# A change to a kernel

A Trainium2 kernel in Tile. Each change is traced through the code before it is run; then its result is given, and at the end why.

## The inputs

From the reference program:

~~~python
D_MODEL = 2048
BATCH = 1
SEQ = 512
DEPTH = 1
MIX_WIDTH = D_MODEL
ATTN_WIDTH = MIX_WIDTH // 2
LRU_WIDTH = MIX_WIDTH - ATTN_WIDTH
HEAD_DIM = 64
N_Q_HEADS = ATTN_WIDTH // HEAD_DIM
N_KV_HEADS = 4
Q_PER_KV = N_Q_HEADS // N_KV_HEADS
WINDOW = 128
BLOCK = 128
ROPE_THETA = 10000.0
LRU_BLOCK = 64
N_LRU_BLOCKS = LRU_WIDTH // LRU_BLOCK
CONV_WIDTH = 4
CONV_PAD_LEFT = 2
CONV_PAD_RIGHT = CONV_WIDTH - 1 - CONV_PAD_LEFT
LRU_C = 8.0
PEER_HEADS = 8
PEER_QDIM = 256
PEER_HALF = PEER_QDIM // 2
N_KEYS = 128
N_EXPERTS = N_KEYS * N_KEYS
PEER_TOPK = 16
PEER_CHUNK = 128
EPS = 1e-6
NEG = -1e30
Q_COLS = N_Q_HEADS * HEAD_DIM
KV_COLS = N_KV_HEADS * HEAD_DIM
IN_COLS = Q_COLS + 2 * KV_COLS + 2 * LRU_WIDTH
kernel_name = "hymba_swa_rglru_peer_encoder"
~~~

The reference program's inputs, by name, type and shape:

~~~text
x: float32 [1, 512, 2048]
g_mix: float32 [1, 2048]
w_in: float32 [1, 2048, 3584]
sink: float32 [1, 16]
conv_w: float32 [1, 4, 1024]
conv_b: float32 [1, 1024]
fwd_wa: float32 [1, 16, 64, 64]
fwd_ba: float32 [1, 1024]
fwd_wx: float32 [1, 16, 64, 64]
fwd_bx: float32 [1, 1024]
fwd_lam: float32 [1, 1024]
bwd_wa: float32 [1, 16, 64, 64]
bwd_ba: float32 [1, 1024]
bwd_wx: float32 [1, 16, 64, 64]
bwd_bx: float32 [1, 1024]
bwd_lam: float32 [1, 1024]
g_attn_out: float32 [1, 1024]
g_lru_out: float32 [1, 1024]
w_out: float32 [1, 2048, 2048]
g_ffn: float32 [1, 2048]
w_pq: float32 [1, 2048, 2048]
sub_k1: float32 [1, 8, 128, 128]
sub_k2: float32 [1, 8, 128, 128]
u_emb: float32 [1, 16384, 2048]
v_emb: float32 [1, 16384, 2048]
g_final: float32 [2048]
~~~

## The kernel

This version passes the check below. Parts that the changes do not touch are left out, as marked.

~~~python
from contextlib import ExitStack
import numpy as np
import concourse.bass as bass
import concourse.tile as tile
from concourse import mybir
from concourse._compat import with_exitstack
F32 = mybir.dt.float32
F32R = mybir.dt.float32r
I32 = mybir.dt.int32
U32 = mybir.dt.uint32
AF = mybir.ActivationFunctionType
ALU = mybir.AluOpType
AX = mybir.AxisListType
PSUM = bass.MemoryType.PSUM
DRAM = bass.MemoryType.DRAM
S = 512
D = 2048
KD = D // 128
NT = S // 128
# ... lines 20 to 24 left out
NH = 8
TOPK = 16
NSLOT = NH * TOPK
# ... lines 28 to 32 left out
NBA = 32
NBB = 16
NB1 = NBA + NBB
TD = DW - NB1
TB = 28
NTB = TD // TB
PR = 8
NP = NBLK // PR
LEAD = 1
# ... lines 42 to 47 stand in the diff
C_CB = 48
C_BA = 56
C_BX = 72
C_LAM = 88
C_GA = 104
C_GB = 112
NCOL = 120
def stage_plan():
# ... lines 56 to 62 stand in the diff
    for n in range(len(G_STEPS)):
        if n == 2:
            tasks += [("lists", 2)]
# ... lines 66 to 80 stand in the diff
            t = tasks.pop(0)
            if t[0] == "g":
                cost, arg = ((1.37, 2.2, 1.22), (2.06, 0.6, 1.22))[t[1] % 2], t[1]
            elif t[0] == "pre":
# ... lines 85 to 100 stand in the diff
        hooks.append(cur)
    nbg = -(-len(hooks) // 4)
    hooks += [[] for _ in range(4 * nbg - len(hooks))]
    lead0 = nbg + N_TRANS
    done, runs, order = lead0, [], [("u", b) for b in range(lead0)]
    order += [("w", b) for b in range(PR + LEAD)]
    for g in range(NP - 1):
        b0 = (g + 1) * PR
        r = NBLK - done if g == NP - 2 else min(max(3, b0 + PR + LEAD - done), NBLK - done)
        todo, run = list(range(b0 + LEAD, b0 + PR)), []
        if g:
            order.append(("w", b0))
        for i in range(r):
# ... lines 114 to 116 left out
            run.append(now)
            order += [("w", b) for b in now] + [("u", done + i)]
        assert not todo or todo == [NBLK - 1]
        order += [("w", b) for b in todo]
        done += r
        runs.append(run)
    seen, spilled = [], set()
    for kind, b in order:
        if kind == "u":
            seen.append(b)
        elif b < seen[-1] - 1:
            spilled.add(b)
    return hooks, lead0, runs, spilled
@with_exitstack
def tile_encoder(
    ctx: ExitStack,
    tc: tile.TileContext,
    x: bass.AP,
    xt: bass.AP,
    cols: bass.AP,
    w1: bass.AP,
    w2: bass.AP,
    gw: bass.AP,
    sink: bass.AP,
    w_out: bass.AP,
    w_pq: bass.AP,
    sk: bass.AP,
    u_t: bass.AP,
    u_emb: bass.AP,
    v_emb: bass.AP,
    v_t: bass.AP,
    g_ffn: bass.AP,
    g_final: bass.AP,
    ident: bass.AP,
    iota: bass.AP,
    rope: bass.AP,
    mask: bass.AP,
    out: bass.AP,
):
    nc = tc.nc
    V, A, P, T = nc.vector, nc.scalar, nc.gpsimd, nc.tensor
    def pool(name, bufs=1, side="left", **kw):
        es = ExitStack()
        p = es.enter_context(tc.tile_pool(name=name, bufs=bufs, side=side, reuse_waits="tile", **kw))
# ... lines 161 to 163 left out
    hooks, lead0, runs, spilled = stage_plan()
    const, _ = pool("const")
    rawp, _ = pool("raw", bufs=3)
    hip, _ = pool("hi", bufs=2)
    lop, _ = pool("lo", bufs=2)
    stat, _ = pool("stat", bufs=2)
    psA = ctx.enter_context(tc.tile_pool(name="psA", bufs=4, space=PSUM))
    psB = ctx.enter_context(tc.tile_pool(name="psB", bufs=2, space=PSUM))
    psC = ctx.enter_context(tc.tile_pool(name="psC", bufs=2, space=PSUM))
    dram = ctx.enter_context(tc.tile_pool(name="dram", bufs=1, space=DRAM))
# ... lines 174 to 180 stand in the diff
    eps_sb = const.tile([128, 1], F32, name="eps_sb")
    cols_sb = const.tile([128, NCOL], F32, name="cols_sb")
    def col(c):
        return cols_sb[:, c:c + 1]
    srcs = []
    w1_order = [0, 2]
    for ct in range(2, 8):
        w1_order += [2 * ct - 3, 2 * ct]
    w1_order += [13, 15]
    for i in w1_order:
        srcs.append((w1[i], "p k c -> p (k c)"))
    for c in (2, 0, 1):
        for kq in range(4):
            srcs.append((w2[c, kq], "p k c -> p (k c)"))
    for half in (1, 0):
        for c in range(4):
            for kq in range(2):
                srcs.append((w_out[c, 2 * half + kq], "p k c -> p (k c)"))
    for c in range(4):
        for kq in range(4):
            srcs.append((w_pq[c, kq], "p k c -> p (k c)"))
# ... lines 202 to 217 left out
    st = {"next": 0, "split": 0, "xp": None, "defer": False}
# ... lines 219 to 221 left out
    def load(i):
# ... lines 223 to 225 left out
        raw = rawp.tile([128, D], F32, tag="raw", name="raw")
# ... lines 227 to 231 left out
    def split(i):
        load(i)
        raw = raws.pop(i)
        if i < N3 and i % 3 == 2:
            hi = st["xp"].tile([128, D], F32R, tag="hi", name="hi")
            lo = st["xp"].tile([128, D], F32R, tag="lo", name="lo")
        else:
            hi = hip.tile([128, D], F32R, tag="hi", name="hi")
            lo = lop.tile([128, D], F32R, tag="lo", name="lo")
        A.copy(hi, raw)
        pend_lo.append((P if i in on_pool else None if i in on_both else V, lo, raw, hi))
# ... lines 243 to 247 left out
    def flush_lo():
        while pend_lo:
            e, lo, raw, hi = pend_lo.pop(0)
            for en, c in ((e, slice(0, D)),) if e else ((V, slice(0, D // 2)), (P, slice(D // 2, D))):
                en.tensor_tensor(lo[:, c], raw[:, c], hi.bitcast(F32)[:, c], op=ALU.subtract)
            if st["defer"]:
                load(st["split"] + 2)
    def ahead(n):
        while st["split"] < min(st["next"] + n, len(srcs)):
            split(st["split"])
            st["split"] += 1
    def take(n=2):
        ahead(min(n, N3 - st["next"]) if st["next"] + 2 < N3 else min(n, 2))
        i = st["next"]
        st["next"] += 1
        return parts.pop(i)
# ... lines 264 to 267 left out
    def rstd_of(ssq, n, w=1):
        r = stat.tile([128, w], F32, tag=f"rstd{w}", name="rstd")
        A.activation(out=r, in_=ssq, func=AF.Sqrt, scale=1.0 / n, bias=eps_sb)
        V.reciprocal(out=r, in_=r)
# ... lines 272 to 276 left out
    xsp, xs_close = pool("xs", bufs=4, side="right")
# ... lines 278 to 281 left out
    rstd = const.tile([128, NT], F32, name="rstd")
    rstd8 = const.tile([128, NT], F32, name="rstd8")
    rstdb = const.tile([128, NT], F32, name="rstdb")
    rstda = const.tile([128, NT], F32, name="rstda")
    sums = const.tile([128, 2, NB1], F32, name="sums")
# ... lines 287 to 297 left out
    P.dma_start(out=id_sb, in_=ident)
# ... lines 299 to 307 left out
    P.memset(ones, 1.0)
    V.tensor_scalar(out=nl, in0=lam, scalar1=-1.0, scalar2=None, op0=ALU.mult)
    V.tensor_tensor(sg, lam, nl, op=ALU.min)
    A.activation(out=sg, in_=sg, func=AF.Sigmoid)
    V.tensor_scalar(out=hb, in0=cols_sb[:, C_BA:C_BA + 32], scalar1=0.5, scalar2=None, op0=ALU.mult)
    V.tensor_scalar(out=t1, in0=sg, scalar1=-1.0, scalar2=2.0, op0=ALU.mult, op1=ALU.add)
    V.reciprocal(out=t1, in_=t1)
    V.tensor_tensor(t1, t1, sg, op=ALU.mult)
    V.tensor_tensor(t2, t1, t1, op=ALU.mult)
    V.tensor_scalar(out=sp2, in0=t2, scalar1=1.0 / 17, scalar2=None, op0=ALU.mult)
    for n in (15, 13, 11, 9, 7, 5, 3):
        V.scalar_tensor_tensor(out=sp2, in0=sp2, scalar=1.0 / n, in1=t2, op0=ALU.add, op1=ALU.mult)
    V.scalar_tensor_tensor(out=sp2, in0=sp2, scalar=1.0, in1=t1, op0=ALU.add, op1=ALU.mult)
    V.tensor_scalar(out=nl, in0=nl, scalar1=0.0, scalar2=None, op0=ALU.max)
    V.scalar_tensor_tensor(out=sp2, in0=sp2, scalar=2.0, in1=nl, op0=ALU.mult, op1=ALU.add)
    V.tensor_scalar(out=sp2, in0=sp2, scalar1=2.0, scalar2=None, op0=ALU.mult)
    V.tensor_scalar(out=sp4, in0=sp2, scalar1=-2.0, scalar2=None, op0=ALU.mult)
# ... lines 325 to 339 left out
    for tt in range(NT):
        raw = xsp.tile([128, D], F32, tag="xs", name="xs")
        nc.sync.dma_start(out=raw, in_=x[tt * 128:(tt + 1) * 128, :])
        A.activation(out=raw, in_=raw, func=AF.Square, accum_out=ssq[:, tt:tt + 1])
# ... lines 344 to 347 left out
    V.tensor_scalar(out=rstd8, in0=r4, scalar1=HD ** -0.5, scalar2=None, op0=ALU.mult)
    xs_close()
    V.memset(sums, 0.0)
    V.tensor_reduce(out=sums[:, 0, 0:NBA], in_=id_sb.rearrange("p (q t) -> p t q", q=4), op=ALU.add, axis=AX.X)
    V.tensor_reduce(out=sums[:, 1, NBA:NB1], in_=id_sb.rearrange("p (q t) -> p t q", q=8), op=ALU.add, axis=AX.X)
    V.tensor_reduce(out=pick8, in_=id_sb.rearrange("p (q t) -> p q t", q=8), op=ALU.add, axis=AX.X)
# ... lines 354 to 364 left out
        P.dma_start(out=t[0:64, :, 0:64], in_=gw[ct, 0:64])
        P.dma_start(out=t[64:128, :, 64:128], in_=gw[ct, 64:128])
# ... lines 367 to 369 left out
    for tt in range(NT):
        rb = lru2.tile([128, 128], F32, tag="rb", name="rb", bufs=NT)
        V.tensor_scalar(out=rb, in0=id_sb, scalar1=0.0, scalar2=rstd[:, tt:tt + 1], op0=ALU.mult, op1=ALU.add)
# ... lines 373 to 384 left out
        V.tensor_scalar(out=cv, in0=xrp[:, 0:S], scalar1=col(C_CW + ct), scalar2=col(C_CB + ct),
                        op0=ALU.mult, op1=ALU.add)
# ... lines 387 to 393 left out
            p = psA.tile([128, S], F32, tag="A", name=f"ps_gate{g}")
# ... lines 395 to 444 left out
        V.tensor_tensor(h, q[0][0], q[1][0], op=ALU.add)
        hs[ct] = h
    def lru_gelu(ct):
        A.activation(out=gls[ct], in_=gls[ct], func=AF.Gelu_apprx_tanh)
    def lru_out(ct):
        y, gl = hs.pop(ct), gls.pop(ct)
        V.tensor_tensor(y, y, gl, op=ALU.mult)
# ... lines 452 to 457 left out
        A.activation(out=ylh[:, ct, :], in_=y, func=AF.Copy, scale=col(C_GB + ct))
        V.scalar_tensor_tensor(out=yll[:, ct, :], in0=y, scalar=col(C_GB + ct),
                               in1=ylh[:, ct, :].bitcast(F32), op0=ALU.mult, op1=ALU.subtract)
    def gate_in(ct, ps):
        gl = lru2.tile([128, S], F32, tag="gl", name="gl", bufs=2)
        V.tensor_tensor(gl, ps, rbc, op=ALU.mult)
        gls[ct] = gl
    w01 = [take(2), take(2)]
    ps_0, ps_1 = [psA.tile([128, S], F32, tag="A", name="ps_cm") for _ in range(2)]
# ... lines 467 to 472 left out
    for tt in range(NT):
# ... lines 474 to 505 left out
        for kq in range(c_units):
# ... lines 507 to 529 left out
    for tt in range(NT):
# ... lines 531 to 547 left out
    P.dma_start(out=rope_sb, in_=rope)
    P.dma_start(out=mask_sb, in_=mask)
    P.dma_start(out=sink_sb, in_=sink.to_broadcast([128, NQ]))
    def do_rope(src, nh, tt, dst):
# ... lines 552 to 554 left out
        x1, x2 = s4[:, :, 0, :], s4[:, :, 1, :]
        a = rop.tile([128, nh, 32], F32, tag="ra", name="ra")
        b = rop.tile([128, nh, 32], F32, tag="rb", name="rb")
        V.tensor_tensor(a, x1, bc(0), op=ALU.mult)
        P.tensor_tensor(b, x2, bc(1), op=ALU.mult)
# ... lines 560 to 562 left out
        V.tensor_tensor(a2, x2, bc(0), op=ALU.mult)
        P.tensor_tensor(b2, x1, bc(1), op=ALU.mult)
# ... lines 565 to 572 left out
        A.activation(out=s[:, 0:256], in_=ps[:, 0:256], func=AF.Copy, scale=rstd[:, tt:tt + 1])
        A.activation(out=vt[:, tt, :], in_=ps[:, 256:512], func=AF.Copy, scale=rstd[:, tt:tt + 1])
# ... lines 575 to 582 left out
        A.activation(out=s, in_=ps, func=AF.Copy, scale=rstd8[:, tt:tt + 1])
# ... lines 584 to 589 left out
    _, ps = next(gen)
# ... lines 591 to 594 left out
        for kq, ps in gen:
# ... lines 596 to 601 left out
    ps_l0 = [psA.tile([128, 512], F32, tag="A", name=f"ps_l{tt}") for tt in range(NT)]
# ... lines 603 to 606 left out
        for tt in range(NT):
# ... lines 608 to 616 left out
    x20p, _ = pool("x20")
# ... lines 618 to 621 left out
    x2 = [x20p.tile([128, D], F32, name="x2_0")]
    for tt in (3, 2, 1):
        x2.insert(1, x2p.tile([128, D], F32, name=f"x2_{tt}"))
    yah = yta.tile([128, 8, S], F32R, name="yah")
    yal = yta.tile([128, 8, S], F32R, name="yal")
    for tt in range(NT):
        P.dma_start(out=x2[tt], in_=x[tt * 128:(tt + 1) * 128, :])
# ... lines 629 to 645 left out
        V.tensor_reduce(out=m, in_=s[:, :, 0:nk], op=ALU.max, axis=AX.X)
        V.tensor_tensor(m, m, skv, op=ALU.max)
        V.tensor_tensor(es, skv, m, op=ALU.subtract)
        V.tensor_scalar(out=m, in0=m, scalar1=-1.0, scalar2=None, op0=ALU.mult)
        return dict(n=n, pr=pr, s=s, m=m, es=es, k0=k0, nk=nk)
    def att_exp(f):
        s, m, es, nk = f["s"], f["m"], f["es"], f["nk"]
        den = att.tile([128, 2], F32, tag="den", name="den", bufs=4)
        A.activation(out=es, in_=es, func=AF.Exp)
        for hh in range(2):
            A.activation(out=s[:, hh, 0:nk], in_=s[:, hh, 0:nk], func=AF.Exp, bias=m[:, hh:hh + 1],
                         accum_out=den[:, hh:hh + 1])
        f["den"] = den
    def att_tr(f):
# ... lines 660 to 662 left out
        for hh in range(2):
# ... lines 664 to 668 left out
            f["p"].append(p)
    def att_pv(f):
# ... lines 671 to 677 left out
        V.tensor_tensor(den, den, es, op=ALU.add)
        V.reciprocal(out=den, in_=den)
        if pr == 0:
            y_cur[n] = att1.tile([128, 8, 2, HD], F32, tag="ya", name="y_att")
        V.tensor_tensor(y_cur[n][:, pr], ps[:, 0:128].rearrange("p (a b) -> p a b", a=2),
                        den.unsqueeze(2).to_broadcast([128, 2, HD]), op=ALU.mult)
    def att_out(n):
        y = y_cur.pop(n).rearrange("p a b c -> p (a b c)")
        for q in range(2):
            jk = att1.tile([128, 512], F32, tag="jk", name="jk")
            A.activation(out=jk, in_=y[:, q * 512:(q + 1) * 512], func=AF.Square, accum_out=ssqh[:, n, q:q + 1])
        return n, y
    def att_yt(n, y, q):
# ... lines 691 to 694 left out
        V.tensor_tensor(yt, pt.rearrange("p (j t) -> p j t", j=4),
                        cols_sb[:, C_GA + 4 * q:C_GA + 4 * q + 4].unsqueeze(2).to_broadcast([128, 4, 128]),
                        op=ALU.mult)
        d = (slice(None), slice(4 * q, 4 * q + 4), slice(n * 128, (n + 1) * 128))
        A.copy(yah[d], yt)
        V.tensor_tensor(yal[d], yt, yah[d].bitcast(F32), op=ALU.subtract)
    def att_gen():
        prev = []
        outs = []
        for n in range(NT):
            for pr in range(8):
                f = att_scores(n, pr)
                prev.append(f)
                yield
# ... lines 709 to 711 left out
                yield
                if len(prev) > 3:
                    g = prev.pop(0)
# ... lines 715 to 718 left out
                yield
                while outs:
                    att_yt(*outs.pop(0))
                    yield
        att_pv(prev[0])
        att_tr(prev[1])
        yield
        att_tr(prev[2])
        att_pv(prev[1])
        yield
        att_pv(prev[2])
        o = att_out(NT - 1)
        yield
        att_yt(*o, 0)
        yield
        att_yt(*o, 1)
    def add_tile0(c, tt, p, r):
        d = x2[tt][:, c * 512:(c + 1) * 512]
        V.scalar_tensor_tensor(out=d, in0=p, scalar=r[:, tt:tt + 1], in1=d, op0=ALU.mult, op1=ALU.add)
    ag = att_gen()
    for c in range(4):
        ps = ps_l0 if c == 0 else [psA.tile([128, 512], F32, tag="A", name=f"ps_l{tt}") for tt in range(NT)]
        for kq in range(2):
            if c == 0 and kq == 0:
                continue
            hi, lo = take()
            for kk in range(4):
                k = 4 * kq + kk
                cc = slice(kk * 512, (kk + 1) * 512)
                for tt in range(NT):
                    d = slice(tt * 128, (tt + 1) * 128)
# ... lines 750 to 752 left out
                    next(ag, None)
    for _ in ag:
        pass
    V.tensor_reduce(out=ssqa, in_=ssqh, op=ALU.add, axis=AX.X)
    ra4 = rstd_of(ssqa, 1024, NT)
# ... lines 758 to 762 left out
    xnp, _ = pool("xn", side="right")
    H1 = xnp.tile([128, KD, DW], F32R, name="H1")
    L1 = xnp.tile([128, KD, DW], F32R, name="L1")
    uap, _ = pool("ua", bufs=3, side="right")
    gbp, gb_close = pool("gb", side="right")
    gbc = gbp.tile([128, D], F32, name="gbc")
    P.dma_start(out=gbc, in_=g_ffn.to_broadcast([128, D]))
    sq4 = gbp.tile([128, NT, 4], F32, name="sq4")
    jk4 = gbp.tile([128, 512], F32, name="jk4")
    def sq_piece(c, tt):
        A.activation(out=jk4, in_=x2[tt][:, c * 512:(c + 1) * 512], func=AF.Square, accum_out=sq4[:, tt, c:c + 1])
    def add_tile(c, tt, p, r):
        d = x2[tt][:, c * 512:(c + 1) * 512]
        V.scalar_tensor_tensor(out=d, in0=p, scalar=r[:, tt:tt + 1], in1=d, op0=ALU.mult, op1=ALU.add)
        sq_piece(c, tt)
    def norm_tile(tt):
        xn = gbp.tile([128, D], F32, tag="xn", name="xn", bufs=3)
        sq = stat.tile([128, 1], F32, tag="sqx", name="sqx")
        V.tensor_reduce(out=sq, in_=sq4[:, tt, :], op=ALU.add, axis=AX.X)
        r = rstd_of(sq, D)
        if tt:
            A.dma_start(out=x2d[(tt - 1) * 128:tt * 128, :], in_=x2[tt])
        h0, h1 = slice(0, 1024), slice(1024, 2048)
        V.scalar_tensor_tensor(out=xn[:, h0], in0=x2[tt][:, h0], scalar=r, in1=gbc[:, h0],
                               op0=ALU.mult, op1=ALU.mult)
# ... lines 788 to 797 stand in the diff
            for j in range(4):
                T.transpose(pt[:, j * 128:(j + 1) * 128], xn[:, (4 * q + j) * 128:(4 * q + j + 1) * 128], id_sb)
            if tt == 0:
                hd, ld = H0[:, 4 * q:4 * q + 4, :], L0[:, 4 * q:4 * q + 4, :]
            else:
                d = slice((tt - 1) * 128, tt * 128)
                hd, ld = H1[:, 4 * q:4 * q + 4, d], L1[:, 4 * q:4 * q + 4, d]
            p3 = pt.rearrange("p (j t) -> p j t", j=4)
            A.copy(hd, p3)
            V.tensor_tensor(ld, p3, hd.bitcast(F32), op=ALU.subtract)
    def mm_z(tt, w, kq):
        d = slice(tt * 128, (tt + 1) * 128)
        for kk in range(4):
            k, cc = 4 * kq + kk, slice(kk * 512, (kk + 1) * 512)
# ... lines 812 to 815 left out
    for c in range(3):
        for kq, ps in piece(2, xsl(yah), xsl(yal)):
# ... lines 818 to 820 left out
        for tt in range(NT):
            add_tile(c, tt, ps[tt], rstda)
    wz.append(take(1))
    order = (1, 2, 3, 0)
    ps_z = {}
    for tt, p, tag in ((1, psB, "B"), (2, psB, "B"), (0, psA, "A"), (3, psA, "A")):
        ps_z[tt] = p.tile([128, 512], F32, tag=tag, name=f"ps_z{tt}")
    mm_z(1, wz[0], 0)
    mm_z(2, wz[0], 0)
    mm_z(1, wz[1], 1)
# ... lines 831 to 836 stand in the diff
    ahead(1)
    xnt_tile(2, xn2)
    mm_z(3, wz[1], 1)
    late = {2: (3, add_norm(3))}
    mm_z(0, wz[1], 1)
    late[3] = (0, add_norm(0))
    yta_close()
    x2_close()
    lst, _ = pool("lst")
    idx1 = lst.tile([128, NB1], I32, name="idx1")
    gate1 = lst.tile([128, NB1], F32, name="gate1")
    lst2, lst2_close = pool("lst2")
    h0p, h0_close = pool("h0")
    idx = lst.tile([128, NSLOT], I32, name="idx")
    gate0 = lst.tile([128, NSLOT], F32, name="gate0")
    ef = lst2.tile([128, NSLOT], F32, name="ef")
    io_sb = lst2.tile([128, 128], F32, name="io_sb")
    P.dma_start(out=io_sb, in_=iota)
    rep1 = lst2.tile([128, 128], F32, name="rep1")
# ... lines 856 to 859 left out
    i1f = lst2.tile([128, NT, NSLOT], F32, name="i1f")
    i2f = lst2.tile([128, NT, NSLOT], F32, name="i2f")
    gts = lst2.tile([128, NT, NSLOT], F32, name="gts")
    H0 = h0p.tile([128, KD, 128], F32R, name="H0")
    L0 = h0p.tile([128, KD, 128], F32R, name="L0")
    def piece_hook(tt):
        if tt in late:
            xnt_tile(*late.pop(tt))
    def xh_of(t0, t1):
        return lambda k, tt: t0[:, k, :] if tt == 0 else t1[:, k, (tt - 1) * 128:tt * 128]
    pieces0 = piece(4, xh_of(H0, H1), xh_of(L0, L1), order)
    next(pieces0)
    gb_close()
    xnp, _ = pool("xn0", side="right")
    gat, _ = pool("gat", bufs=4, side="right")
    rt1, rt1_close = pool("rt1")
    rt2, rt2_close = pool("rt2", bufs=2)
    sk_sb = rt1.tile([128, 16, 128], F32, name="sk_sb")
    P.dma_start(out=sk_sb, in_=sk)
    io16 = io_sb[:, 0:16].unsqueeze(1).to_broadcast([128, 32, 16])
# ... lines 880 to 895 left out
    def route_tr():
        if queue:
            c, tt, q = queue.pop(0)
            qt = rt1.tile([128, 4, 128], F32, tag="qt", name="qt")
            transposes(q, 4, qt)
            cur["sc"] = (c, tt, qt)
    def route_sc():
        if "sc" in cur:
            c, tt, qt = cur.pop("sc")
# ... lines 905 to 907 left out
            sc = rt2.tile([128, 4, 128], F32, tag="sc", name="sc", bufs=1)
            A.copy(sc.rearrange("p a b -> p (a b)"), ps)
# ... lines 910 to 912 left out
            top16([(sc[:, j, :], tv[:, j, :], ti[:, j, :]) for j in range(4)])
            V.tensor_copy(tf, ti)
            cur["pair"] = (c, tt, tv, tf)
    def route_pair():
        if "pair" not in cur:
            return
        c, tt, tv, tf = cur.pop("pair")
        v4 = tv.rearrange("p (h s) k -> p h s k", s=2)
        V.tensor_tensor(cand[:, :, 0:64].rearrange("p h (a b) -> p h a b", a=4),
                        v4[:, :, 0, 0:4].unsqueeze(3).to_broadcast([128, 2, 4, 16]),
                        v4[:, :, 1, :].unsqueeze(2).to_broadcast([128, 2, 4, 16]), op=ALU.add)
        V.tensor_tensor(cand[:, :, 64:112].rearrange("p h (b a) -> p h b a", b=3)[:, :, :, 0:12],
                        v4[:, :, 0, 4:16].unsqueeze(2).to_broadcast([128, 2, 3, 12]),
                        v4[:, :, 1, 0:3].unsqueeze(3).to_broadcast([128, 2, 3, 12]), op=ALU.add)
        pos = rt2.tile([128, 2, 16], U32, tag="pos", name="pos")
        h0 = 2 * c * 16
        top16([(cand[:, h, :], gts[:, tt, h0 + 16 * h:h0 + 16 * h + 16], pos[:, h, :]) for h in range(2)])
# ... lines 930 to 933 left out
        V.tensor_scalar(out=pa[:, 0, :], in0=pos2, scalar1=4, scalar2=None, op0=ALU.logical_shift_right)
        V.tensor_scalar(out=pa[:, 1, :], in0=pos2, scalar1=15, scalar2=None, op0=ALU.bitwise_and)
        V.tensor_copy(pf, pa)
        V.scalar_tensor_tensor(out=ab[:, 2, :], in0=pf[:, 1, :], scalar=4.0, in1=pf[:, 0, :],
                               op0=ALU.add, op1=ALU.subtract)
        V.scalar_tensor_tensor(out=ab[:, 0, :], in0=pf[:, 0, :], scalar=3.5, in1=ab[:, 2, :],
                               op0=ALU.is_ge, op1=ALU.mult)
        P.tensor_tensor(ab[:, 1, :], pf[:, 1, :], ab[:, 0, :], op=ALU.subtract)
        P.tensor_tensor(ab[:, 0, :], pf[:, 0, :], ab[:, 0, :], op=ALU.add)
        fs = []
        for s, dst in ((0, i1f), (1, i2f)):
            eq = rt2.tile([128, 32, 16], F32, tag=f"eq{s}", name="eq")
            P.tensor_tensor(eq, ab[:, s, :].unsqueeze(2).to_broadcast([128, 32, 16]), io16, op=ALU.subtract)
            fs.append((dst[:, tt, h0:h0 + 32], eq, tf, s))
        cur["pick"] = fs
    def route_sum():
        for d, eq in cur.pop("sum", ()):
            V.tensor_reduce(out=d, in_=eq, op=ALU.add, axis=AX.X)
    def route_pick():
        if "pick" not in cur:
            return
        fs = cur.pop("pick")
        for d, eq, tf, s in fs:
            A.activation(out=eq, in_=eq, func=AF.Abs)
            A.activation(out=eq, in_=eq, func=AF.Relu, scale=-1.0, bias=1.0)
            for h in range(2):
                P.tensor_tensor(eq[:, 16 * h:16 * h + 16, :], eq[:, 16 * h:16 * h + 16, :],
                                tf[:, 2 * h + s, :].unsqueeze(1).to_broadcast([128, 16, 16]), op=ALU.mult)
        cur["sum"] = [(d, eq) for d, eq, tf, s in fs]
    def route_hook(kq, n):
        if n == -1:
            route_pair()
            flush_lo()
            route_sum()
        elif n == 0:
            route_tr()
        elif n == 1:
            route_sc()
# ... lines 972 to 982 stand in the diff
    sms = {}
    def softmax_a(t0, t1):
        g3 = gts[:, t0:t1, :].rearrange("p t (h k) -> p (t h) k", h=NH)
        n = (t1 - t0) * NH
        sm = lst2.tile([128, n], F32, name=f"sm{t0}")
        sms[t0] = (g3, n, sm)
        V.tensor_reduce(out=sm, in_=g3, op=ALU.max, axis=AX.X)
        V.tensor_tensor(g3, g3, sm.unsqueeze(2).to_broadcast([128, n, TOPK]), op=ALU.subtract)
        A.activation(out=gts[:, t0:t1, :], in_=gts[:, t0:t1, :], func=AF.Exp)
    def softmax_b(t0):
        g3, n, sm = sms.pop(t0)
        V.tensor_reduce(out=sm, in_=g3, op=ALU.add, axis=AX.X)
        V.reciprocal(out=sm, in_=sm)
        V.tensor_tensor(g3, g3, sm.unsqueeze(2).to_broadcast([128, n, TOPK]), op=ALU.mult)
    def g_lists(tt):
        lt = lst2.tile([128, 3, 128], F32, tag="lt", name="lt", bufs=2)
        pt = psC.tile([128, 512], F32, tag="C", name="pt_l")
        for j, src in enumerate((i1f, i2f, gts)):
            T.transpose(pt[:, j * 128:(j + 1) * 128], src[:, tt, :], id_sb)
        A.copy(lt.rearrange("p a b -> p (a b)"), pt[:, 0:384])
        return lt
    lts = {}
    acts = {}
    def u_block(b, hook=None, beside=None):
# ... lines 1007 to 1010 left out
        for k in range(KD):
            c = slice(k * 128, (k + 1) * 128)
            mm3(ps[:, 0:TD], hi[:, c], lo[:, c], H1[:, k, NB1:], L1[:, k, NB1:], k == 0, k == KD - 1)
            if hook and k % 4 == 3:
                flush_lo()
                hook()
        ga = uap.tile([128, TD], F32, tag="ga", name="ga")
        A.activation(out=ga, in_=ps[:, 0:TD], func=AF.Gelu_apprx_tanh)
        if b in ad_at:
# ... lines 1020 to 1091 stand in the diff
        V.tensor_tensor(o, io_sb.unsqueeze(1).to_broadcast([128, NB, 128]),
                        lt[:, j, ta:ta + NB].unsqueeze(2).to_broadcast([128, NB, 128]), op=ALU.is_equal)
        return o
    def g_onehots(n):
        if n < len(G_STEPS):
            tm, ta = G_STEPS[n]
            As[n] = g_one(lts[tm], ta, 0)
            if n % 2 == 0:
                V.tensor_tensor(As[n], As[n], lts[tm][:, 2, ta:ta + NB].unsqueeze(2).to_broadcast([128, NB, 128]),
                                op=ALU.mult)
        n -= 1
        if 0 <= n < len(G_STEPS):
            tm, ta = G_STEPS[n]
            Bs[n] = g_one(lts[tm], ta, 1)
            if n % 2:
                for t in range(NB):
                    A.activation(out=As[n][:, t, :], in_=As[n][:, t, :], func=AF.Copy,
                                 scale=lts[tm][:, 2, ta + t:ta + t + 1])
    def flush_evac(keep=1):
        while len(evac) > keep:
            stg, o, ps, dst = evac.pop(0)
# ... lines 1113 to 1115 left out
    def g_step(n):
        flush_evac()
        g_onehots(n + G_AHEAD + 1)
        tt, ta = G_STEPS[n]
        B, Ao = Bs.pop(n), As.pop(n)
        at, o = divmod((tt - 1) * 128 + ta - NB1, TB)
        if o == 0:
            gst["stg"] = gst["p"].tile([128, NBLK, TB], F32, tag="stg", name="stg")
        ps = psA.tile([128, NB, 128], F32, tag="A", name="ps_G")
        for t in range(NB):
            T.matmul(ps[:, t, :], B[:, t, :], Ao[:, t, :], start=True, stop=True)
# ... lines 1127 to 1138 stand in the diff
        prs = [psC.tile([128, 512], F32, tag="C", name=f"pt_r{g}") for g in range(2)]
        for pr, r in zip(prs, (slice(0, NBA), slice(NBA, NB1))):
            for j, src in enumerate((ef[r], gts[r, 1, :])):
                T.matmul(pr[:, 128 * j:128 * j + 128], rep1[r, :], src, start=True, stop=True)
        p4 = prs[0][:, 0:256].rearrange("p (a m q) -> p a q m", a=2, q=4)
        for q in range(4):
            r = slice(NBA * q, NBA * (q + 1))
            V.tensor_copy(idx1[r, 0:32], p4[r, 0, q, :])
            V.tensor_copy(gate1[r, 0:32], p4[r, 1, q, :])
        tmp = rt2.tile([128, 4, 128], F32, tag="sc", name="tmp8", bufs=1)
        t3 = tmp[:, 0:2, :].rearrange("p a (m q) -> p (a m) q", q=8)
        V.tensor_tensor(t3, prs[1][:, 0:256].rearrange("p (m q) -> p m q", q=8),
                        pick8.unsqueeze(1).to_broadcast([128, 32, 8]), op=ALU.mult)
        t1 = rt2.tile([128, 4, 16], F32, tag="tv", name="tmp1")
# ... lines 1153 to 1162 stand in the diff
        h0_close()
        gst["oh"], gst["oh_close"] = pool("oh")
        gst["p"], gst["close"] = pool("gst", bufs=2)
# ... lines 1166 to 1172 stand in the diff
        hk = iter(hooks[4 * b:4 * b + 4])
        def hook():
            for name, arg in next(hk):
                do[name](arg)
        u_block(b, hook)
    flush_evac(0)
    gst["close"]()
    gst["oh_close"]()
    lst2_close()
    accp, _ = pool("acc")
    wp, _ = pool("w", bufs=PR + LEAD)
    gp, _ = pool("G", bufs=2)
    grp, _ = pool("gr", bufs=3)
    acc = accp.tile([128, KD, TD], F32, name="acc")
# ... lines 1187 to 1189 left out
    def reload():
        if back:
            b = back.pop(0)
# ... lines 1193 to 1198 left out
    def weigh(b):
        G, j = Gs[b // GRP], b % GRP
        ga = back_t.pop(b) if b in back_t else acts.pop(b)
# ... lines 1202 to 1206 left out
        V.tensor_tensor(Wl, ga, Wh.bitcast(F32), op=ALU.subtract)
# ... lines 1208 to 1212 left out
    due = {"now": 0.0, "per": (2 * (NSLOT + NB1) - ticks["n"]) / (2 * NBLK - PR - lead0 + N_TRANS)}
    late_ev = []
    def beside(ws=(), gather=True):
        if gather:
            due["now"] += due["per"]
        if due["now"] >= 1.0:
            due["now"] -= 1.0
            next(gg, None)
        flush_lo()
        while late_ev:
            v_evict(*late_ev.pop(0))
        for b in ws:
            weigh(b)
        while due["now"] >= 1.0:
            due["now"] -= 1.0
            next(gg, None)
    for i in range(N_TRANS):
        ws = ((), (), (), range(3), range(3, 6), range(6, PR + LEAD))[i]
        u_block(lead0 - N_TRANS + i, beside=lambda: beside(ws))
        if i == 0:
            for _ in range(3):
# ... lines 1234 to 1237 left out
    def v_unit(g, c, ws, gather=True):
# ... lines 1239 to 1241 left out
        for s in range(2):
            ps = psA.tile([128, 512], F32, tag="A", name="ps_v")
            for j in range(PR):
                cc = slice(j * 256 + s * 128, j * 256 + s * 128 + 128)
# ... lines 1246 to 1249 left out
            pss.append(ps)
        return pss
    def v_evict(g, c, pss):
        for s, ps in enumerate(pss):
            d = acc[:, 2 * c + s, :]
            if g == 0:
                A.copy(d, ps[:, 0:TD])
            else:
                V.tensor_tensor(d, ps[:, 0:TD], d, op=ALU.add)
    gf_t = {}
    def final_gen():
        gf_t["sq"] = stat.tile([128, NT + 1, 4], F32, name="sqf")
        o1 = gat.tile([128, D], F32, tag="gat", name="o1")
        gf_t["o"] = [gat.tile([128, D], F32, tag="gat", name="o") for _ in DEN[1:]]
        A.dma_start(out=o1[0:NB1], in_=x2d[0:NB1, :])
        xv = H1.rearrange("p k t -> p (k t)").bitcast(F32)
        gf_t["xr"] = []
        for i, (r0, n) in enumerate(DEN):
            v = xv[:, i * D:(i + 1) * D]
            nc.sync.dma_start(out=v[0:n], in_=x2d[r0:r0 + n, :])
            gf_t["xr"].append(v)
        yield
        for c in range(4):
            d = slice(c * 512, (c + 1) * 512)
            ps = psC.tile([128, 512], F32, tag="C", name="ps_1")
            T.matmul(ps[0:NB1], sums[:, 0, :], out1["acc"][:, d], start=True, stop=False)
            T.matmul(ps[0:NB1], sums[:, 1, :], x2[0][:, d], start=False, stop=True)
            V.tensor_tensor(o1[0:NB1, d], ps[0:NB1], o1[0:NB1, d], op=ALU.add)
            if c == 1:
                yield
        gf_t["gf"] = gf = xnp.tile([128, D], F32, tag="x", name="gf")
        P.dma_start(out=gf, in_=g_final.to_broadcast([128, D]))
        A.dma_start(out=x2[0], in_=x0d)
        yield
        for o, i, r0, n in ((o1, 1, 128, NB1), (x2[0], 0, 0, 128)):
            for c in range(4):
                d = slice(c * 512, (c + 1) * 512)
                jk = jk_tile()
                A.activation(out=jk[0:n], in_=o[0:n, d], func=AF.Square, accum_out=gf_t["sq"][0:n, i, c:c + 1])
            r = out_rstd(i, n)
            yield
            V.scalar_tensor_tensor(out=o[0:n], in0=o[0:n], scalar=r[0:n], in1=gf[0:n], op0=ALU.mult, op1=ALU.mult)
            nc.sync.dma_start(out=out[r0:r0 + n, :], in_=o[0:n])
            if i == 1:
                gf_t["o"].append(gat.tile([128, D], F32, tag="gat", name="o"))
            yield
# ... lines 1296 to 1298 left out
    def out_rstd(i, n):
        sq = stat.tile([128, 1], F32, tag="sqx", name="sqo")
        V.tensor_reduce(out=sq[0:n], in_=gf_t["sq"][0:n, i, :], op=ALU.add, axis=AX.X)
        r = stat.tile([128, 1], F32, tag="rstd1", name="rstd")
        A.activation(out=r[0:n], in_=sq[0:n], func=AF.Sqrt, scale=1.0 / D, bias=eps_sb[0:n])
        V.reciprocal(out=r[0:n], in_=r[0:n])
        return r
    DEN = ((NB1, 128 - NB1), (128, 128), (256, 128))
    def out_piece(i, c, o, n):
        d = slice(c * 512, (c + 1) * 512)
        jk = jk_tile()
        A.activation(out=jk[0:n], in_=o[0:n, d], func=AF.Square, accum_out=gf_t["sq"][0:n, i, c:c + 1])
# ... lines 1311 to 1314 left out
        V.tensor_scalar(out=o[0:n, h0], in0=o[0:n, h0], scalar1=r[0:n], scalar2=None, op0=ALU.mult)
        nc.sync.dma_start(out=out[r0:r0 + n, h0], in_=o[0:n, h0])
        A.activation(out=o[0:n, h1], in_=o[0:n, h1], func=AF.Copy, scale=r[0:n])
        A.dma_start(out=out[r0:r0 + n, h1], in_=o[0:n, h1])
    def final(q):
        d = slice(q * 512, (q + 1) * 512)
        for i, (r0, n) in enumerate(DEN):
            t0 = r0 - NB1
# ... lines 1323 to 1350 left out
    for _ in fin:
# ... lines 1352 to 1354 left out
    for i, (r0, n) in enumerate(DEN):
        out_tile(2 + i, gf_t["o"][i], 128 + r0, n)
def _layout(inp):
# ... lines 1358 to 1370 left out
    ], axis=1)
# ... lines 1372 to 1397 left out
    r["mask"] = np.concatenate([np.where(j >= i, 0.0, NEG), np.zeros((128, 128)), np.where(j <= i, 0.0, NEG)],
                               axis=1).astype(f)
# ... lines 1400 to 1403 left out
def kernel(**inputs):
# ... lines 1405 to 1409 left out
    for name in _INS:
        a = lay[name]
        arrays[f"in_{name}_dram"] = a
        args.append(nc.dram_tensor(f"in_{name}_dram", a.shape, mybir.dt.from_np(a.dtype), kind="ExternalInput").ap())
    for i, (shape, dtype) in enumerate(_OUTS):
        dt = mybir.dt.from_np(np.dtype(dtype))
        args.append(nc.dram_tensor(f"out_{i}_dram", shape, dt, kind="ExternalOutput").ap())
# ... lines 1417 to 1420 left out
~~~

## The check

Each version is built for the chip and then run in the instruction-level simulator with its race detector on. The run must end, and the outputs must be finite and agree with the reference within bounds. A version can fail by a data race, a semaphore race, a deadlock, NaN or inf, wrong values, a read of memory that it has not written, or a refusal by the build. The simulator fills memory that was never written with NaN and refuses most reads of bytes that still belong to an earlier tile. Tile gives a tile its slot at its first write; tiles of one tag take their slots in the order in which the code first writes them, while other ready work may be reordered; a deadlock over slots is found when the kernel is built.

## Change 1, to the kernel above

~~~diff
--- before.py
+++ after.py
@@ -42,6 +42,7 @@
 NB = 4
 G_AHEAD = 3
 N_TRANS = 6
+P5_TICKS = ((2, 2), (3, 0), (3, 2))
 G_STEPS = [(tt, t) for tt in range(1, NT) for t in range(NB1 if tt == 1 else 0, 128, NB)]
 C_GMIX = 0
 C_CW = 16
@@ -56,7 +57,7 @@
     tr, sc, pick = ("tr", 0.0, 0.6, 0.6), ("sc", 6.8, 0.6, 1.3), ("pick", 0.0, 2.5, 0.0)
     pair, total = ("pair", 5.5, 0.0, 0.0), ("sum", 1.4, 0.0, 0.0)
     tasks = [tr, pair, total, sc, pick, pair, total, pick, tr, sc, total,
-             ("soft_a", 0, 0.9), ("soft_b", 0, 1.5), ("prime", 0.0, 0.0, 0.0), pair, pick, tr, sc, total,
+             ("t0", 3), pair, pick, tr, sc, total,
              ("soft_a", 1, 0.9), ("soft_b", 1, 1.0), pair, pick, ("rep", 1.6, 0.0, 1.4), tr, sc, total,
              pair, pick, ("lists", 1), total, ("soft_a", 2, 1.7), ("free", 0.0, 0.0, 0.0), ("soft_b", 2, 1.7)]
     tasks += [("pre", m) for m in range(G_AHEAD + 1)]
@@ -66,15 +67,15 @@
         if G_STEPS[min(n + G_AHEAD + 2, len(G_STEPS) - 1)] == (3, 0):
             tasks += [("lists", 3)]
         tasks += [("g", n)]
-    hooks, ticks_on, since = [], False, 0.0
-    pe, dve, act = 0.0, 4.0, 0.0
+    hooks, since = [], 0.0
+    pe, dve, act = 0.0, 8.0, 0.0
     while tasks:
         if len(hooks) % 4 == 0:
             dve, act = dve + 2.35, act + 2.4
         pe += 1.94
         cur = []
         while tasks and max(dve, act) <= pe:
-            if ticks_on and since >= (1.8 if tasks[0][0] != "g" else 2.4):
+            if since >= (1.8 if tasks[0][0] != "g" else 2.4):
                 cur.append(("tick", None))
                 dve, since = dve + 2.35, 0.0
                 continue
@@ -85,16 +86,15 @@
                 cost, arg = (1.8, 0.6, 0.0), t[1]
             elif t[0] == "lists":
                 cost, arg = (0.0, 0.5, 0.9), t[1]
+            elif t[0] == "t0":
+                cost, arg = (1.8, 0.3, 0.0), t[1]
             elif t[0] in ("soft_a", "soft_b"):
                 cost, arg = (t[2], 0.5, 0.0), t[1]
             else:
                 cost, arg = t[1:], None
             cur.append((t[0], arg))
             dve, act, pe = dve + cost[0], act + cost[1], pe + cost[2]
-            if t[0] == "prime":
-                ticks_on, since = True, -6.0
-            if ticks_on:
-                since += cost[0]
+            since += cost[0]
             if t[0] in ("tr", "soft_a", "lists", "pair") or t[0] == "g" and t[1] % 2:
                 break
         dve, act = max(dve, pe - 2), max(act, pe - 2)
@@ -174,7 +174,7 @@
     gd = dram.tile([128, NTB, NBLK, TB], F32, name="gd")
     x2d = dram.tile([DW, D], F32, name="x2d")
     x0d = dram.tile([128, D], F32, name="x0d")
-    xnd = dram.tile([128 + NB1, D], F32, name="xnd")
+    xnd = dram.tile([3, 128, D], F32, name="xnd")
     ad = dram.tile([len(spilled), 128, TD], F32, name="ad")
     ad_at = {b: i for i, b in enumerate(sorted(spilled))}
     id_sb = const.tile([128, 128], F32, name="id_sb")
@@ -788,10 +788,12 @@
         A.activation(out=xn[:, h1], in_=x2[tt][:, h1], func=AF.Copy, scale=r)
         P.tensor_tensor(xn[:, h1], xn[:, h1], gbc[:, h1], op=ALU.mult)
         if tt == 0:
-            P.dma_start(out=xnd[0:128, :], in_=xn)
-        if tt == 1:
-            P.dma_start(out=xnd[128:128 + NB1, :], in_=xn[0:NB1, :])
+            P.dma_start(out=xnd[0], in_=xn)
         return xn
+    def replicate(xn):
+        for i, r0, n in ((1, 0, NBA), (2, NBA, NBB)):
+            for q in range(128 // n):
+                nc.sync.dma_start(out=xnd[i, n * q:n * (q + 1), :], in_=xn[r0:r0 + n, :])
     def xnt_tile(tt, xn, p0=psB, t0="B"):
         for q in range(4):
             pt = (p0, psC)[q % 2].tile([128, 512], F32, tag=(t0, "C")[q % 2], name="pt_x")
@@ -831,6 +833,7 @@
     xn1 = add_norm(1)
     mm_z(2, wz[1], 1)
     xn2 = add_norm(2)
+    replicate(xn1)
     mm_z(3, wz[0], 0)
     xnt_tile(1, xn1, psA, "A")
     mm_z(0, wz[0], 0)
@@ -972,11 +975,96 @@
         else:
             route_pick()
     st["defer"] = True
+    ticks = {"n": 0}
+    def step():
+        ticks["n"] += 1
+        next(gg, None)
+    def tile0(c):
+        d = slice(32 * c, 32 * c + 32)
+        g = gts[:, 0, d].rearrange("p (h k) -> p h k", k=TOPK)
+        sm = lst2.tile([128, 2], F32, tag="sm_t", name="sm_t", bufs=2)
+        V.scalar_tensor_tensor(out=ef[:, d], in0=i1f[:, 0, d], scalar=128.0, in1=i2f[:, 0, d],
+                               op0=ALU.mult, op1=ALU.add)
+        V.tensor_copy(idx[:, d], ef[:, d])
+        V.tensor_reduce(out=sm, in_=g, op=ALU.max, axis=AX.X)
+        V.tensor_tensor(g, g, sm.unsqueeze(2).to_broadcast([128, 2, TOPK]), op=ALU.subtract)
+        A.activation(out=gts[:, 0, d], in_=gts[:, 0, d], func=AF.Exp)
+        V.tensor_reduce(out=sm, in_=g, op=ALU.add, axis=AX.X)
+        V.reciprocal(out=sm, in_=sm)
+        V.tensor_tensor(gate0[:, d].rearrange("p (h k) -> p h k", k=TOPK), g,
+                        sm.unsqueeze(2).to_broadcast([128, 2, TOPK]), op=ALU.mult)
+        if c == 0:
+            next(gg)
+    def gather_gen():
+        a_t, w_t = {}, {}
+        xs_t = {}
+        def load_x(h):
+            xs_t["x"] = t = xnp.tile([128, D], F32, tag="x", name="xng")
+            P.dma_start(out=t, in_=xnd[max(0, h - NH + 1)])
+        def issue(kind, h, k):
+            s = h * TOPK + k
+            ix = idx[:, s:s + 1] if h < NH else idx1[:, s - NSLOT:s - NSLOT + 1]
+            g = gat.tile([128, D], F32, tag="gat", name="g" + kind)
+            P.indirect_dma_start(out=g, out_offset=None, in_=u_emb if kind == "u" else v_emb,
+                                 in_offset=bass.IndirectOffsetOnAxis(ap=ix, axis=0))
+            return g
+        def u_step(g, h, k):
+            if k == 0:
+                a_t[h] = lst.tile([128, TOPK], F32, tag="act", name="act", bufs=2)
+            V.scalar_tensor_tensor(out=g, in0=g, scalar=1.0, in1=xs_t["x"], op0=ALU.mult, op1=ALU.mult,
+                                   accum_out=a_t[h][:, k:k + 1])
+            if k == TOPK - 1:
+                act_step(h)
+        def act_step(h):
+            w = lst.tile([128, TOPK], F32, tag="w", name="w", bufs=3)
+            A.activation(out=w, in_=a_t.pop(h), func=AF.Gelu_apprx_tanh)
+            gt = gate0[:, h * TOPK:(h + 1) * TOPK] if h < NH else gate1[:, (h - NH) * TOPK:(h - NH + 1) * TOPK]
+            V.tensor_tensor(w, w, gt, op=ALU.mult)
+            w_t[h] = w
+        def v_step(g, h, k):
+            wk = w_t[h][:, k:k + 1]
+            if h == NH and k == 0:
+                out1["acc"] = xnp.tile([128, D], F32, tag="x", name="acc1")
+            d = out1["acc"] if h in (NH, NH + 1) else x2[0]
+            if h >= NH and k == 0 and h != NH + 1:
+                V.tensor_scalar(out=d, in0=g, scalar1=wk, scalar2=None, op0=ALU.mult)
+            else:
+                V.scalar_tensor_tensor(out=d, in0=g, scalar=wk, in1=d, op0=ALU.mult, op1=ALU.add)
+            if h == NH - 1 and k == TOPK - 1:
+                P.dma_start(out=x0d, in_=x2[0])
+        seq = []
+        for h in range(NH):
+            seq += [f for k in range(TOPK) for f in (("u", h, k), ("v", h - 1, k)) if f[1] >= 0]
+        seq += [("v", NH - 1, k) for k in range(6)]
+        for h in (NH, NH + 1):
+            for k in range(TOPK):
+                seq += [("u", h, k)]
+                if k in (5, 11):
+                    seq += [("v", NH - 1, 6 + 2 * (h - NH) + (k > 5))]
+        seq += [("v", NH - 1, k) for k in range(10, TOPK)]
+        seq += [("u", NH + 2, k) for k in range(TOPK)]
+        seq += [("v", h, k) for h in (NH, NH + 1, NH + 2) for k in range(TOPK)]
+        load_x(0)
+        tiles = [issue(*f) for f in seq[:3]]
+        yield
+        for n, (kind, h, k) in enumerate(seq):
+            if n + 3 < len(seq):
+                tiles.append(issue(*seq[n + 3]))
+            (u_step if kind == "u" else v_step)(tiles.pop(0), h, k)
+            if (kind, h) == ("v", NH - 1) and k in (0, 10):
+                load_x(NH + k // 10)
+            yield
+    out1 = {}
+    gg = gather_gen()
     for c in range(4):
         pc = pieces0 if c == 0 else piece(4, xh_of(H0, H1), xh_of(L0, L1), hook=route_hook)
         for kq, ps in pc:
             flush_lo()
-        for tt in order if c == 0 else range(NT):
+            if c and kq == 1:
+                tile0(c - 1)
+            if (c, kq) in P5_TICKS:
+                step()
+        for tt in range(NT):
             q = rt1.tile([128, 512], F32, tag=f"q{tt}", name=f"q{tt}")
             A.copy(q, ps[tt])
             queue.append((c, tt, q))
@@ -1020,72 +1108,6 @@
             A.dma_start(out=ad[ad_at[b]], in_=ga)
         else:
             acts[b] = ga
-    def gather_gen():
-        a_t, w_t = {}, {}
-        xs_t = {}
-        def load_x(h):
-            xs_t["x"] = t = xnp.tile([128, D], F32, tag="x", name="xng")
-            if h == 0:
-                A.dma_start(out=t, in_=xnd[0:128, :])
-            else:
-                r0, n = (128, NBA) if h == NH else (128 + NBA, NBB)
-                for q in range(128 // n):
-                    A.dma_start(out=t[n * q:n * (q + 1)], in_=xnd[r0:r0 + n, :])
-        def issue(kind, h, k):
-            s = h * TOPK + k
-            ix = idx[:, s:s + 1] if h < NH else idx1[:, s - NSLOT:s - NSLOT + 1]
-            g = gat.tile([128, D], F32, tag="gat", name="g" + kind)
-            P.indirect_dma_start(out=g, out_offset=None, in_=u_emb if kind == "u" else v_emb,
-                                 in_offset=bass.IndirectOffsetOnAxis(ap=ix, axis=0))
-            return g
-        def u_step(g, h, k):
-            if k == 0:
-                a_t[h] = lst.tile([128, TOPK], F32, tag="act", name="act", bufs=2)
-            V.scalar_tensor_tensor(out=g, in0=g, scalar=1.0, in1=xs_t["x"], op0=ALU.mult, op1=ALU.mult,
-                                   accum_out=a_t[h][:, k:k + 1])
-            if k == TOPK - 1:
-                act_step(h)
-        def act_step(h):
-            w = lst.tile([128, TOPK], F32, tag="w", name="w", bufs=3)
-            A.activation(out=w, in_=a_t.pop(h), func=AF.Gelu_apprx_tanh)
-            gt = gate0[:, h * TOPK:(h + 1) * TOPK] if h < NH else gate1[:, (h - NH) * TOPK:(h - NH + 1) * TOPK]
-            V.tensor_tensor(w, w, gt, op=ALU.mult)
-            w_t[h] = w
-        def v_step(g, h, k):
-            wk = w_t[h][:, k:k + 1]
-            if h == NH and k == 0:
-                out1["acc"] = xnp.tile([128, D], F32, tag="x", name="acc1")
-            d = out1["acc"] if h in (NH, NH + 1) else x2[0]
-            if h >= NH and k == 0 and h != NH + 1:
-                V.tensor_scalar(out=d, in0=g, scalar1=wk, scalar2=None, op0=ALU.mult)
-            else:
-                V.scalar_tensor_tensor(out=d, in0=g, scalar=wk, in1=d, op0=ALU.mult, op1=ALU.add)
-            if h == NH - 1 and k == TOPK - 1:
-                A.dma_start(out=x0d, in_=x2[0])
-        seq = []
-        for h in range(NH):
-            seq += [f for k in range(TOPK) for f in (("u", h, k), ("v", h - 1, k)) if f[1] >= 0]
-        seq += [("v", NH - 1, k) for k in range(6)]
-        for h in (NH, NH + 1):
-            for k in range(TOPK):
-                seq += [("u", h, k)]
-                if k in (5, 11):
-                    seq += [("v", NH - 1, 6 + 2 * (h - NH) + (k > 5))]
-        seq += [("v", NH - 1, k) for k in range(10, TOPK)]
-        seq += [("u", NH + 2, k) for k in range(TOPK)]
-        seq += [("v", h, k) for h in (NH, NH + 1, NH + 2) for k in range(TOPK)]
-        load_x(0)
-        tiles = [issue(*f) for f in seq[:3]]
-        yield
-        for n, (kind, h, k) in enumerate(seq):
-            if n + 3 < len(seq):
-                tiles.append(issue(*seq[n + 3]))
-            (u_step if kind == "u" else v_step)(tiles.pop(0), h, k)
-            if (kind, h) == ("v", NH - 1) and k in (0, 10):
-                load_x(NH + k // 5)
-            yield
-    out1 = {}
-    gg = gather_gen()
     As, Bs, evac, gst = {}, {}, [], {}
     def g_one(lt, ta, j):
         o = gst["oh"].tile([128, NB, 128], F32, tag="AB"[j], name="oh" + "AB"[j], bufs=G_AHEAD + 2 - j)
@@ -1127,12 +1149,7 @@
         evac.append((gst["stg"], o, ps, gd[:, at] if o + NB == TB else None))
     def soft_b(t0):
         softmax_b(t0)
-        if t0 == 0:
-            V.tensor_copy(gate0, gts[:, 0, :])
-            V.scalar_tensor_tensor(out=ef, in0=i1f[:, 0, :], scalar=128.0, in1=i2f[:, 0, :],
-                                   op0=ALU.mult, op1=ALU.add)
-            V.tensor_copy(idx, ef)
-        elif t0 == 1:
+        if t0 == 1:
             V.scalar_tensor_tensor(out=ef[0:NB1], in0=i1f[0:NB1, 1, :], scalar=128.0, in1=i2f[0:NB1, 1, :],
                                    op0=ALU.mult, op1=ALU.add)
     def rep_lists():
@@ -1153,10 +1170,6 @@
         V.tensor_reduce(out=t1[:, 0:2, :].rearrange("p a b -> p (a b)"), in_=t3, op=ALU.add, axis=AX.X)
         V.tensor_copy(idx1[:, 32:48], t1[:, 0, :])
         V.tensor_copy(gate1[:, 32:48], t1[:, 1, :])
-    ticks = {"n": 0}
-    def step():
-        ticks["n"] += 1
-        next(gg, None)
     def free_rt():
         rt2_close()
         rt1_close()
@@ -1166,7 +1179,7 @@
     do = {"pair": lambda _: route_pair(), "sum": lambda _: route_sum(), "tr": lambda _: route_tr(), "sc": lambda _: route_sc(),
           "pick": lambda _: route_pick(), "soft_a": lambda t: softmax_a(t, (1, 2, 4)[t]),
           "soft_b": soft_b, "free": lambda _: free_rt(), "g": g_step, "tick": lambda _: step(),
-          "prime": lambda _: next(gg), "rep": lambda _: rep_lists(), "pre": g_onehots, "lists": lambda t: lts.update({t: g_lists(t)})}
+          "t0": tile0, "rep": lambda _: rep_lists(), "pre": g_onehots, "lists": lambda t: lts.update({t: g_lists(t)})}
     flush_lo()
     psS[:] = [psA, "A"]
     for b in range(lead0 - N_TRANS):
~~~

### Trace

1. The diff in order.
- `P5_TICKS` names three (c, kq) pairs for ticks.
- `stage_plan` drops `soft_a 0`, `soft_b 0` and `prime`, adds `("t0", 3)`, and ticks from the start.
- `xnd` becomes `[3, 128, D]`.
- `norm_tile` writes only `xnd[0]`. `replicate(xn1)` writes `xnd[1]` and `xnd[2]` with sync DMAs.
- `tile0(c)` works on columns 32c to 32c+31 of `ef`, `idx`, `gts`, `gate0`, with new tag `sm_t` in `lst2`.
- `gather_gen` moves up; `load_x` becomes one P DMA and the `x0d` store moves to P.
- The route loop calls `tile0(c - 1)` at kq 1 and `step()` at `P5_TICKS`. The c = 0 queue order becomes 0..3.
- `soft_b` loses its t0 == 0 branch; the `do` table changes.

2. Are the `xnd` shapes right? For i=1, n=32, q runs 0..3 and rows 32q..32q+31 take `xn[0:32]`. For i=2, n=16, q runs 0..7, the last writing rows 112..127 from `xn[32:48]`. All 128 rows of each plane are filled. `load_x` reads `xnd[max(0, h - NH + 1)]`: h=0 gives 0, h=8 gives 1, h=9 gives 2. The call is `load_x(NH + k // 10)` at k 0 and 10, so h is 8 and 9. Head 10's u steps follow the second load. This agrees in contents with the removed 32-row and 16-row loops.

3. Do names exist when used? `gather_gen` closes over `idx`, `idx1`, `gat`, `xnp`, `lst`, `gate0`, all created before the route loop; `xnp` is by then pool `xn0`. `out1` and `gg` stand before the loop. `As`, `Bs` remain below and are not used by it. `ticks` and `step` are defined before both users.

4. Slots. `gat` has 4 buffers: the first `next(gg)` issues 3 tiles and each step issues one more before using the oldest, so at most 4 are live. Tag `x` has one slot: load 0, load 1, `acc1` and load 2 must be set against each other. `seq` puts all u of heads 8 and 9, then v(7,10), which triggers load 2, then u(10,·), then v(8,0), which creates `acc1`. Load 1 is last read at u(9,15), before load 2; load 2 is last read at u(10,15), before `acc1`. No cycle.

5. Can the early ticks outrun the indices? The first `next(gg)` issues slots 0..2, and three steps at (2,2), (3,0), (3,2) bring this to slot 5. All lie in columns 0..31, so in `tile0(0)`'s range. Head 6, which needs `tile0(3)`, is far beyond; `t0` stands eleven tasks into the plan. `("t0", 3)` follows tr, sc, pair, pick and the `total` of (3,0). That `total` writes `i1f[:, 0, 96:128]`, so this call has its inputs.

6. Do the three other calls have theirs? `tile0(0)` opens with `in0=i1f[:, 0, d]`, `in1=i2f[:, 0, d]`. The only writer is `V.tensor_reduce(out=d, in_=eq...)` in `route_sum`, fed by `cur["sum"]` from `route_pick`, which is fed by `route_pair`. The queue is filled after piece 0 ends, so piece 1's kq=0 is the first chance.

7. Where does `piece` yield? Its body is left out. However `next(pieces0)` precedes `gb_close()`, and the late transposes read `xn` from that pool through `piece_hook`. This indicates that unit kq=0 runs before its yield, so the loop body at kq=1 comes after units 0 and 1.

8. Hook order inside a unit is also left out. The numbering -1, 0, 1, else suggests -1 first. The plan's opening tests this: `tr, pair, total, sc, pick, pair, total` holds 5 pairs, 5 picks and 6 totals with 4 tr. With -1 first, units 0..3 of piece 3 leave pair(2,3) and sum(2,2) pending: 5 pairs, 5 picks and 6 sums, an exact match. With -1 last, 4 pairs and 5 sums would remain, and the first `pair`, costed at 5.5, would do nothing. Guards make that harmless, so the count supports -1 first without proving it.

9. Trace piece 1 with -1 first.
- kq=0: pair none, sum none, tr(tile 0), sc(tile 0) sets `cur["pair"]`, pick none.
- kq=1: pair(tile 0) writes `gts[:, 0, 0:32]` and sets `cur["pick"]`; sum none; tr and sc of tile 1; pick(tile 0) sets `cur["sum"]`.
- body at kq=1: `tile0(0)` reads `i1f[:, 0, 0:32]`.
- kq=2: pair(tile 1), then sum(tile 0) writes those columns.

The read comes one unit before the first write. Dependencies follow the code's order, so no semaphore can bring the later write forward. At that point nothing at all has written `i1f`.

10. Consequence: `ef` would be formed from bytes of `i1f` and `i2f` never written, copied into `idx`, and used as row offsets by the first gathers. `tile0(1)` and `tile0(2)` have the same lag for their columns. The softmax half would be sound, since `gts` is written by `route_pair` at kq=1.

11. Remaining places. `tile0` subtracts and exponentiates `gts[:, 0, d]` in place, with nothing later reading tile 0's raw scores: `soft_a` now runs for 1 and 2 only. `ef` is reused by the t0 == 1 branch after the `tensor_copy` into `idx`, and Tile tracks that. The `x0d` store on P and its read on A are DRAM accesses under one tile, so they are also tracked. `sm_t` adds 8 bytes per buffer. `xnd[0]` is written on P and read on P. One DMA queue does not order completion, as the Trainium skill's DMA page states, but the tile dependency puts a semaphore wait there.

12. Weighing. All new DRAM traffic, slot use and index arithmetic close. What stays open is `tile0(c - 1)` at kq == 1 against `route_sum` of tile 0 at kq == 2. It rests on a hook order inferred from the numbering and from the plan's count. If it holds, it occurs on every schedule, and the read of unwritten `i1f` is met before any bad gather. If -1 were called last, sum(tile 0) would land inside unit 1 and the version would pass. The forecast is a read of memory not yet written.

Verdict before the run: it reads memory that it has not written, or goes out of bounds (chance of passing: 39 in 100).

### Result

The version read memory that it had not written, or went out of bounds.

~~~text
RuntimeError: Attempt to read data for sbuf tensor i1f_4923 (id: 604) accessed memory that's potentially conflicting with
  - x2_3_2587 (line 624, id: 315)
~~~

## Trying a fix

Steps 6, 9 and 10 found this fault: `tile0(c - 1)` at kq == 1 precedes the `route_sum` that writes its columns. The refused read is of `i1f_4923` (id 604); its bytes still belong to `x2_3_2587` (id 315, line 624), because no write has yet claimed them.

~~~diff
--- before.py
+++ after.py
@@ -1061,5 +1061,5 @@
         for kq, ps in pc:
             flush_lo()
-            if c and kq == 1:
+            if c and kq == 2:
                 tile0(c - 1)
             if (c, kq) in P5_TICKS:
~~~

At kq == 2 the unit's first hook has likely run `route_sum` for tile 0, so both index lists hold the 32 columns that `tile0` reads. The first gathers are then issued at (1, 2), before the ticks at (2, 2), (3, 0) and (3, 2), whose slots stay within columns 0 to 31. No space is added. The remaining risks are the left-out hook order and a later fault that the early stop hid; both seem small. Chance of passing: 86 in 100.

The patched version passed the check.

The run confirms that `tile0` at kq == 2 finds its inputs; the patched version was not run on a chip. It cures the fault, since the sum now comes before the read. The unit order that the forecast calls likely rests on left-out lines, and the pass agrees with it. The patch gives up one unit of the early start: each of the three calls, and the first gathers, come later. By the same order kq == 3 should also do, which was not run.

## Why change 1 failed

The check's own rule decides: most reads of bytes that still belong to an earlier tile are refused, this one among them, and a later write in code order cannot serve an earlier read. Before the change, the removed `t0 == 0` branch of `soft_b` protected these lines: the plan placed it after the sums of tile 0. A chip would be harmed, by the code (not run): stale floats would go into `ef`, then `idx`, then the row offsets of `indirect_dma_start`.

The trace in hindsight. The forecast was right. Step 9 decided it.

Step 8 words one count falsely. It says the opening `tr, pair, total, sc, pick, pair, total` "holds 5 pairs, 5 picks and 6 totals with 4 tr"; that snippet holds 2 pairs, 1 pick, 2 totals and 1 tr. The numbers 5, 5, 6 and 4 are right for the whole plan, so the inference stands.

Step 11 counts 8 bytes per buffer for `sm_t`; that is its data, and its slot is padded to 32 bytes per partition, which changes nothing here.

Steps 7, 8 and 12 rested on left-out bodies, and so did step 9, which builds on the first two. The refusal, with the pass of the patched version at kq == 2, supports -1 coming first. Step 12's claim that with the other order "the version would pass" was a guess and was not run.

To carry over. When a consumer is inserted into a software-pipelined loop, count the stages from the queue to the write of each operand separately. Here `gts` was ready one unit before `i1f` and `i2f`.
